# A change to a kernel

A Trainium2 kernel in Tile for eight cores. Each change is traced through the code before it is run; then its result is given, and at the end why.

## The inputs

From the reference program:

~~~python
D_MODEL = 1024
BATCH = 1
SEQ = 1024
DEPTH = 1
HEAD_DIM = 64
N_Q_HEADS = 8
N_KV_HEADS = 2
Q_PER_KV = N_Q_HEADS // N_KV_HEADS
ATTN_WIDTH = N_Q_HEADS * HEAD_DIM
KV_WIDTH = N_KV_HEADS * HEAD_DIM
WINDOW = 128
BLOCK = 128
N_BUCKETS = 32
MAX_DISTANCE = 128
SSM_HEAD_DIM = 64
SSM_HEADS = 8
SSM_GROUPS = 2
HEADS_PER_GROUP = SSM_HEADS // SSM_GROUPS
SSM_WIDTH = SSM_HEADS * SSM_HEAD_DIM
D_STATE = 128
CONV_K = 4
CHUNK = 128
XBC_WIDTH = SSM_WIDTH + 2 * SSM_GROUPS * D_STATE
MIX_WIDTH = ATTN_WIDTH + SSM_WIDTH
IN_WIDTH = ATTN_WIDTH + 2 * KV_WIDTH + SSM_WIDTH + XBC_WIDTH + SSM_HEADS
D_FF = -(-8 * D_MODEL // (3 * 256)) * 256
EPS = 1e-6
kernel_name = "hymba_swa_sink_ssd_adaln_block"
_first_inputs = setup_float32
_narrow_inputs = setup_float32
~~~

The reference program's inputs, by name, type and shape, before any split over the cores:

~~~text
x: bfloat16 [1, 1024, 1024]
c: bfloat16 [1, 1024]
ada_w: bfloat16 [1, 1024, 6144]
ada_b: bfloat16 [1, 6144]
norm1: bfloat16 [1, 1024]
w_in: bfloat16 [1, 1024, 2312]
conv_w: bfloat16 [1, 4, 1024]
conv_b: bfloat16 [1, 1024]
dt_bias: bfloat16 [1, 8]
A_log: bfloat16 [1, 8]
D_skip: bfloat16 [1, 8]
sinks: bfloat16 [1, 8]
attn_out_norm: bfloat16 [1, 512]
ssm_out_norm: bfloat16 [1, 512]
w_o: bfloat16 [1, 1024, 1024]
norm2: bfloat16 [1, 1024]
w_gate_up: bfloat16 [1, 1024, 5632]
w_down: bfloat16 [1, 2816, 1024]
rel_bias: bfloat16 [32, 8]
final_norm: bfloat16 [1024]
~~~

## The kernel

This version passes the check below. Parts that the changes do not touch are left out, as marked.

~~~python
from contextlib import ExitStack
import ml_dtypes
import numpy as np
from concourse import bass, mybir
from concourse.libnrt import (
    TRN2_NUM_CORES_PER_NODE as NODE,
    PhysicalAddress,
    get_dma_mask_from_physical,
    logical_to_physical_core_id,
)
I32 = mybir.dt.int32
BF, F16, F32 = mybir.dt.bfloat16, mybir.dt.float16, mybir.dt.float32
F = mybir.ActivationFunctionType
A = mybir.AluOpType
AX = mybir.AxisListType.X
EPS = 1e-6
NEG = -1.0e30
ALL8 = ("core_a", "core_b", "hbm")
def input_shard_spec():
    return {
        "c": (None, ALL8),
        "ada_w": (None, ALL8, None),
# ... lines 23 to 31 left out
def _bucket(dist):
    n = np.maximum(dist, 0)
    large = 16 + (np.log(np.maximum(n, 1) / 16) / np.log(128 / 16) * 16).astype(np.int32)
    return np.where(n < 16, n, np.minimum(large, 31)).astype(np.int32)
# ... lines 36 to 50 left out
    flags = np.zeros((8, 128, 16), np.float32)
# ... lines 52 to 60 left out
        flags[r] = row
# ... lines 62 to 65 left out
def _phys(lg, n4):
    return logical_to_physical_core_id(lg, n4, trn_type="TRN2")
# ... lines 68 to 73 left out
        def route(rank, base=base, n4=n4, me=me):
            to = _phys(base + rank, n4)
            pa = PhysicalAddress.from_phys(to)
            return dict(pid=pa.pnc, routing_id=pa.rid, dma_engine_mask=get_dma_mask_from_physical(me, to))
        def incoming(rank, base=base, n4=n4, me=me):
            return bin(get_dma_mask_from_physical(_phys(base + rank, n4), me)).count("1")
        yield r, route, incoming
def kernel(tc, ins, outs):
    nc = tc.nc
    V, S, G, T = nc.vector, nc.scalar, nc.gpsimd, nc.tensor
# ... lines 84 to 89 left out
    ins = {k: v[:] for k, v in ins.items()}
    EXPLN, TANH = "natural_log_exp_and_others", "exp_and_others"
    ET = mybir.EngineType
    es = ExitStack()
    with es:
        cp = es.enter_context(tc.sbuf_pool(name="cp", bufs=1))
        wk = es.enter_context(tc.sbuf_pool(name="wk", bufs=2))
        pp = es.enter_context(tc.psum_pool(name="pp", bufs=8))
        dp = es.enter_context(tc.tile_pool(name="dp", bufs=1, space=bass.MemoryType.DRAM))
        def ps(shape, dt=F32, name="ps"):
            return pp.tile(shape, dt, name=name, tag="b")
        def ct(shape, dt, name, tag=None):
            return cp.tile(shape, dt, name=name, tag=tag or name)
        def after(a, *bs):
            for b in bs:
                tc.add_manual_dep(
                    a.ins,
                    b.ins.name,
                    mybir.DependencyInfo(mybir.DependencyClass.Sync, mybir.DependencyReason.DATA),
                    reason="order",
                )
# ... lines 111 to 140 left out
        nc.scalar.dma_start(out=relb[0:32, :], in_=ins["rel_bias"])
        def ld(dst, src, depth=2, gate=None):
            d = nc.sync.dma_start(out=dst, in_=src)
            if len(queue) >= depth:
                after(d, queue[-depth])
            if gate is not None:
                after(d, gate)
            queue.append(d)
# ... lines 149 to 166 left out
        cbx = ins["conv_b"][0, bass.ds(gpar * 256, 256)].rearrange("(u f) -> u f", u=2)
        cbb = ins["conv_b"][0].rearrange("(s f) -> s f", f=256)[2:4, bass.ds(gpar * 128, 128)]
        G.dma_start(out=prB[16:18, :], in_=cbx)
        G.dma_start(out=prB[18:20, :], in_=cbb)
# ... lines 171 to 173 left out
        slow = mats[:, 384:512]
        kz = ct([128, 2, 384], F16, "kz")
        V.memset(kz[:], 0.0)
        eps = ct([128, 1], F32, "eps")
        V.memset(eps[:], EPS)
        ones1 = ct([1, 128], BF, "ones1")
        V.memset(ones1[:], 1.0)
        ones16 = ct([128, 256], F16, "ones16")
        V.memset(ones16[:], 1.0)
        nhalf = ct([128, 4], F32, "nhalf")
        G.memset(nhalf[:], -0.5)
        onesf = ct([128, 128], F32, "onesf")
        V.memset(onesf[:], 1.0)
        def rstd(dst, ms):
            n = ms.shape[-1]
            l = wk.tile([128, 4], F32, name="lnr")
            S.activation(l[:, 0:n], ms, F.Ln, bias=eps[:])
            S.activation(dst, l[:, 0:n], F.Exp, scale=-0.5)
        def rsq(dst, ms):
            G.tensor_tensor(dst, ms, nhalf[:, 0 : ms.shape[-1]], A.pow)
        def sum_eps(dst, src, wgt, scale=1.0):
            j_ = wk.tile([128, 256], BF, name="sj")
            V.tensor_tensor_reduce(j_[:, 0 : src.shape[-1]], src, wgt, scale, EPS, A.mult, A.add, dst)
        ce = ct([128, 1], F32, "ce")
        cond = ct([128, 1], F16, "cond")
        S.activation(ce[:], c_in[:], F.Exp, scale=-1.0)
        hrow = ct([1, 16], BF, "hrow")
        hnames = ("dt_bias", "A_log", "D_skip", "sinks")
        for n in range(2):
            nc.scalar.dma_start(out=hrow[:, 4 * n : 4 * n + 4], in_=ins[hnames[n]])
        V.tensor_scalar(ce[:], ce[:], 1.0, None, A.add)
        V.reciprocal(ce[:], ce[:])
        V.tensor_tensor(cond[:], ce[:], c_in[:], A.mult)
        kzf = kz[:].rearrange("p e f -> p (e f)")
        def warm(*ns):
            p_ = ps([128, 512], name="warm")
            for n in ns:
                T.matmul(p_[:, 0:n], kzf[:, 0:128], kzf[:, 0:n], start=True, stop=True)
        warm(512, 512, 512)
        pm = ps([128, 16], name="pm")
        for j in range(16):
            T.matmul(pm[:, j : j + 1], ada[:, j * 128 : j * 128 + 128], cond[:], start=True, stop=True)
        pf = ps([4, 384], name="pf")
        T.matmul(pf[:], relb[:], oh[:], start=True, stop=True)
        warm(512, 512, 512, 512)
        prC = ct([12, 128], BF, "prC")
# ... lines 220 to 225 left out
        fdr = dp.tile([4, 384], BF, name="fdr")
        sq = ct([128, 1024], BF, "sq")
        sqv = ct([128, 1024], BF, "sqv", "diag")
        ss = ct([128, 4], F32, "ss")
        rs = ct([128, 3], F32, "rs")
        def square_v(dst, src, acc):
            V.tensor_tensor_reduce(dst, src, src, 1.0 / 1024, 0.0, A.mult, A.add, acc)
        square_v(sqv[:], xt[:, 2, :], ss[:, 2:3])
        V.tensor_copy(fb[:], pf[:])
        G.dma_start(out=fdr[:], in_=fb[:])
        id16 = ct([128, 128], F16, "id16")
        G.tensor_copy(id16[:], ident)
        bias = ct([128, 4, 256], BF, "bias")
        fd = fdr[:]
        win_ap = bass.AP(tensor=fd.tensor, offset=fd.offset + 1, ap=[[1, 128], [384, 4], [1, 256]])
        win = ins["w_in"][0].rearrange("(k p) c -> p k c", p=128)
        wx = ct([128, 8, 512], BF, "wx")
        wq = ct([128, 8, 384], BF, "wq")
        wv = ct([128, 8, 64], BF, "wv")
        wz = ct([128, 8, 260], BF, "wz")
        ld(wx[:, :, 0:256], win[:, :, bass.ds(par * 256 + 1280, 256)], 8, gate=m1_ready)
        flags = ct([128, 16], F32, "flags")
        nc.sync.dma_start(out=flags[:], in_=flags_d[bass.ds(pid, 1), :, :].rearrange("o p f -> (o p) f"))
        ld(wz[:, :, 256:260], win[:, :, bass.ds(par * 4 + 2304, 4)], 8)
        ld(wx[:, :, 256:384], win[:, :, bass.ds(par * 128 + 1792, 128)], 8)
        for n in range(2, 4):
            nc.sync.dma_start(out=hrow[:, 4 * n : 4 * n + 4], in_=ins[hnames[n]])
        ld(mats[:, 128:512], mats_d[:, 128:512], 4)
        ld(wq[:, :, 0:256], win[:, :, bass.ds(par * 256, 256)], 4)
        ld(wq[:, :, 256:320], win[:, :, bass.ds(par * 64 + 512, 64)], 4)
        ld(bias[:], win_ap, 4)
        ld(wx[:, :, 384:512], win[:, :, bass.ds(par * 128 + 2048, 128)], 3)
        ld(ada[:, 2048:4096], ins["ada_w"][0, :, 2048:4096], 3)
        ld(ada[:, 4096:6144], ins["ada_w"][0, :, 4096:6144], 3)
        ld(wv[:], win[:, :, bass.ds(par * 64 + 640, 64)], 3)
        blk = ct([8, 2, 512], BF, "blk")
        wo = ct([128, 4, 1024], BF, "wo")
        wov = ins["w_o"][0]
        def load_mid(gate):
            ld(wz[:, :, 0:256], win[:, :, bass.ds(par * 256 + 768, 256)], 3, gate=gate)
            nc.sync.dma_start(out=prC[0:2, :], in_=row(ins["attn_out_norm"], 2))
            nc.sync.dma_start(out=prC[2:4, :], in_=row(ins["ssm_out_norm"], 2))
            nc.sync.dma_start(out=prC[4:12, :], in_=row(ins["norm2"], 8))
            nc.sync.dma_start(out=blk[:].rearrange("p h f -> p (h f)"), in_=blk_d[:, :])
            for f, o in ((2, 512), (3, 640), (0, 0), (1, 128)):
                ld(wo[:, f, :], wov[bass.ds(par * 256 + o, 128), :], 4)
        wgu_in = ins["w_gate_up"][0].rearrange("(k p) c -> p k c", p=128)
        wg = ct([128, 8, 1408], BF, "wg")
        wu = ct([128, 8, 1408], BF, "wu")
        wd = ct([128, 11, 1024], BF, "wd")
        wdv = ins["w_down"][0].rearrange("(t p) d -> p t d", p=128)
        fnb = ct([128, 1024], BF, "fnb")
        fn_ap = ins["final_norm"]
        late_loads = []
        for o, n in ((0, 256), (256, 256), (512, 448), (960, 448)):
            late_loads.append((wg[:, :, o : o + n], wgu_in[:, :, bass.ds(par * 1408 + o, n)]))
            late_loads.append((wu[:, :, o : o + n], wgu_in[:, :, bass.ds(par * 1408 + 2816 + o, n)]))
        for f in range(0, 11, 3):
            n = min(3, 11 - f)
            late_loads.append((wd[:, f : f + n, :], wdv[:, f : f + n, :]))
        late_loads.append((fnb[:], bass.AP(tensor=fn_ap.tensor, offset=fn_ap.offset, ap=[[0, 128], [1, 1024]])))
        late_loads.reverse()
        def load_more(n, gate=None, depth=2):
            for _ in range(min(n, len(late_loads))):
                dst, src = late_loads.pop()
                ld(dst, src, depth, gate=gate)
                gate = None
        ptp = ps([128, 56], BF, "ptp")
        T.transpose(ptp[:], prA[:], mats[0:56, 0:56])
        ptb = ps([128, 20], BF, "ptb")
        T.transpose(ptb[:], prB[:], mats[0:20, 0:20])
        warm(512, 512, 256)
        S.activation(sq[:], xt[:, 1, :], F.Square, scale=1.0 / 32, accum_out=ss[:, 1:2])
        S.activation(sq[:], xt[:, 0, :], F.Square, scale=1.0 / 32, accum_out=ss[:, 0:1])
        pc = ct([128, 56], F32, "pc")
        V.tensor_copy(pc[:], ptp[:])
        pcb = ct([128, 20], F32, "pcb")
        V.tensor_copy(pcb[:], ptb[:])
        diag = ct([128, 20, 128], BF, "diag")
        def taps(u, e=V):
            for k in range(5):
                c_ = 16 + u if k == 4 else 2 * k + u if u < 2 else 6 + 2 * k + u
                e.tensor_scalar(diag[:, 4 * k + u, :], ident, pcb[:, c_ : c_ + 1], 0.5, A.mult, A.mult)
        mod = ct([128, 48], F32, "mod")
        a1 = ct([128, 8], F32, "a1")
        V.tensor_reduce(mod[:, 0:16], ag1[:].rearrange("p r j -> p j r"), AX, A.add)
        V.tensor_tensor(mod[:, 0:16], mod[:, 0:16], pc[:, 0:16], A.add)
        rstd(rs[:], ss[:, 0:3])
        dgx = ct([128, 3, 128], F16, "dgx")
        for t in (1, 2):
            V.tensor_scalar(dgx[:, t, :], ident, rs[:, t : t + 1], None, A.mult)
        S.activation(dgx[:, 0, :], ident, F.Copy, scale=rs[:, 0:1])
        V.scalar_tensor_tensor(a1[:], mod[:, 8:16], 1.0, pc[:, 48:56], A.add, A.mult)
        triuf = ct([128, 128], F32, "triuf")
        taps(0, G)
        taps(1, G)
        G.tensor_copy(triuf[:], triu)
        taps(2, G)
        hT = ct([128, 8, 384], F16, "hT")
        pxt = []
        for k in range(8):
            p_ = ps([128, 384], name="pxt")
            for t in (1, 2, 0):
                o = t * 128
                T.matmul(p_[:, o : o + 128], xt[:, t, k * 128 : k * 128 + 128], dgx[:, t, :], start=True, stop=True)
            pxt.append(p_)
        for k in range(8):
            if k % 2 == 0:
                V.tensor_scalar(hT[:, k, :], pxt[k][:], a1[:, k : k + 1], mod[:, k : k + 1], A.mult, A.add)
            else:
                S.activation(hT[:, k, :], pxt[k][:], F.Identity, bias=mod[:, k : k + 1], scale=a1[:, k : k + 1])
        def b2(ap):
            return ap.unsqueeze(1).to_broadcast([128, 2, 4])
        def jr(ap):
            return ap.rearrange("p (j r) -> p j r", r=4)
        def b64(ap, n=4):
            return ap.unsqueeze(2).to_broadcast([128, n, 64])
        def hv(ap):
            return ap.rearrange("p (r d) -> p r d", d=64)
        qT = ct([128, 2, 256], F16, "qT")
        at = [{}, {}]
        pk = {}
        def kproj_mm(k0, k1):
            if k0 == 0:
                pk[0] = ps([128, 384], name="pk")
            for k in range(k0, k1):
                T.matmul(pk[0][:], wq[:, k, 256:384], hT[:, k, :], start=k == 0, stop=k == 7)
        def kproj_out():
            S.activation(kz[0:64, 0, :], pk[0][0:64, :], F.Copy)
            S.activation(kz[64:128, 1, :], pk[0][64:128, :], F.Copy)
        def qproj(j):
            pq = [ps([128, 128], name="pq") for _ in range(2)]
            at[j]["pq"] = pq
            for u in range(2):
                for k in range(8):
                    T.matmul(
                        pq[u][:],
                        wq[:, k, u * 128 : u * 128 + 128],
                        hT[:, k, 128 + j * 128 : 256 + j * 128],
                        start=k == 0,
                        stop=k == 7,
                    )
        def qproj_out(j):
            pq = at[j]["pq"]
            for u in range(2):
                S.activation(qT[:, u, j * 128 : j * 128 + 128], pq[u][:], F.Copy, scale=0.125)
        bias0 = ct([128, 4, 256], BF, "bias0")
        sb = ct([128, 4, 256], F32, "sb")
        xbT = ct([128, 4, 264], F16, "xbT")
        px = {}
        def x_mm(u, k):
            T.matmul(px[u][:], wx[:, k, u * 128 : u * 128 + 128], hT[:, k, 125:384], start=k == 0, stop=k == 7)
        def x_out(u, e=V):
            if e is S:
                S.activation(xbT[:, u, 0:3], px[u][:, 0:3], F.Copy, scale=flags[:, 1:2])
                S.activation(xbT[:, u, 3:259], px[u][:, 3:259], F.Copy)
            else:
                V.tensor_scalar(xbT[:, u, 0:3], px[u][:, 0:3], flags[:, 1:2], None, A.mult)
                V.tensor_copy(xbT[:, u, 3:259], px[u][:, 3:259])
        ya = ct([128, 2, 256], F16, "ya")
        ssA = ct([128, 2], F32, "ssA")
        def scores(j):
            a = at[j]
            a["nm"] = wk.tile([128, 4], F32, name="nm")
            a["esk"] = wk.tile([128, 4], F32, name="esk")
            a["rsum"] = wk.tile([128, 4], F32, name="rsum")
            a["s"] = []
            for u in range(2):
                p_ = ps([128, 2, 256], name="pscore")
                a["s"].append(p_)
                for e in range(2):
                    h = 2 * u + e
                    T.matmul(
                        p_[:, e, :],
                        qT[:, u, j * 128 : j * 128 + 128],
                        kz[:, e, j * 128 : j * 128 + 256],
                        start=True,
                        stop=True,
                    )
        def rowmax_u(j, u):
            a = at[j]
            for e in range(2):
                h = 2 * u + e
                b_ = (bias0, bias)[j][:, h, ::-1]
                V.tensor_tensor_reduce(
                    sb[:, h, :], a["s"][u][:, e, :], b_, -1.0, nsnk[:, h : h + 1], A.add, A.min, a["nm"][:, h : h + 1]
                )
        def rowmax_fin(j, u):
            a = at[j]
            h = slice(2 * u, 2 * u + 2)
            V.tensor_tensor(a["esk"][:, h], snk[:, h], a["nm"][:, h], A.add)
        def probs_u(j, u):
            rowmax_u(j, u)
            rowmax_fin(j, u)
            probs(j, 2 * u, 2 * u + 2)
        def probs(j, h0=0, h1=4):
            a = at[j]
            if h0 == 0:
                a["P"] = wk.tile([128, 4, 256], F16, name="Pm", tag="a")
            for h in range(h0, h1):
                S.activation(
                    a["P"][:, h, :],
                    sb[:, h, :],
                    F.Exp,
                    scale=-1.0,
                    bias=a["nm"][:, h : h + 1],
                    accum_out=a["rsum"][:, h : h + 1],
# ... lines 433 to 435 left out
        def ptrans(j):
            a = at[j]
            ppt = ps([128, 4, 128], F16, "ppt")
            ppt2 = ps([128, 4, 128], F16, "ppt")
            for h in range(4):
                for s_ in range(2):
                    T.transpose(
                        (ppt, ppt2)[h // 2][:, 2 * (h % 2) + s_, :], a["P"][:, h, s_ * 128 : s_ * 128 + 128], id16[:]
                    )
            a["ppt"] = ppt, ppt2
        def ptcopy(j):
            a = at[j]
            a["PT"] = wk.tile([128, 8, 128], F16, name="PT", tag="b")
            V.tensor_copy(a["PT"][:, 0:4, :], a["ppt"][0][:])
            S.activation(a["PT"][:, 4:8, :], a["ppt"][1][:], F.Copy)
            V.tensor_tensor(a["rsum"][:], a["rsum"][:], a["esk"][:], A.add)
            V.reciprocal(a["rsum"][:], a["rsum"][:])
        def pvalue(j):
            a = at[j]
            po = ps([128, 4, 64], name="po")
            for h in range(4):
                for s_ in range(2):
                    T.matmul(po[:, h, :], a["PT"][:, 2 * h + s_, :], vt[:, j + s_, :], start=s_ == 0, stop=s_ == 1)
            V.tensor_tensor(hv(ya[:, j, :]), po[:], b64(a["rsum"][:]), A.mult)
            sj = wk.tile([128, 256], BF, name="sj")
            at[j]["ss_ready"] = S.activation(sj[:], ya[:, j, :], F.Square, scale=512 ** -0.5, accum_out=ssA[:, j : j + 1])
            s_ = sem()
            n_ = cc.remote_dma_broadcast_einops(agA[:, j, :], ssA[:, j : j + 1], remote_sem=s_, repeat="R p f -> S p (R f)")
            cc.wait_inc(s_, n_, acquire=[agA[:, j, :]])
        ltd = ct([128, 2, 2, 4, 128], BF, "ltd")
        def decay_ops(j, n0, n1):
            for n in range(n0, n1):
                for hl, r in ((n // 4, n % 4),):
                    d = (dtA, dlo)[hl]
                    sc = d[:, 4 * j + r : 4 * j + r + 1]
                    if j:
                        S.activation(ltd[:, j, hl, r, :], triu, F.Copy, scale=sc)
                    else:
                        G.tensor_scalar(ltd[:, j, hl, r, :], triu, sc, None, A.mult)
        xcT = ct([128, 4, 256], BF, "xcT")
        cv = {}
        def conv_mm(u):
            pcv = ps([128, 256], name="pcv")
            cv[u] = pcv
            T.matmul(pcv[:], diag[:, 16 + u, :], ones16[:], start=True, stop=False)
            for k in (3, 2, 1, 0):
                T.matmul(pcv[:], diag[:, 4 * k + u, :], xbT[:, u, k : k + 256], start=False, stop=k == 0)
        def conv_act(u):
            th = wk.tile([128, 256], F32, name="th", tag="c")
            S.activation(th[:], cv[u][:], F.Tanh)
            V.scalar_tensor_tensor(xcT[:, u, :], th[:], 1.0, cv[u][:], A.add, A.mult)
        def mod2_send():
            pm2 = ps([128, 32], name="pm2")
            for j in range(32):
                T.matmul(pm2[:, j : j + 1], ada[:, 2048 + j * 128 : 2176 + j * 128], cond[:], start=True, stop=True)
            m2 = ct([128, 32], F32, "m2")
            at[0]["m2"] = S.activation(m2[:], pm2[:], F.Copy)
            s_ = sem()
            n2 = cc.remote_dma_broadcast_einops(ag2[:], m2[:], remote_sem=s_, repeat="R p f -> S p R f")
            cc.wait_inc(s_, n2, acquire=[ag2[:]])
        g16 = ct([128, 32], F16, "g16")
        red = ct([128, 2, 32], F32, "red")
        def mod2_recv():
            V.tensor_reduce(red[:, 0, :], ag2[:].rearrange("p r j -> p j r"), AX, A.add)
            G.tensor_tensor(mod[:, 16:48], red[:, 0, :], pc[:, 16:48], A.add)
            G.tensor_copy(g16[:, 0:8], mod[:, 16:24])
        def mod2_rest():
            G.tensor_copy(g16[:, 24:32], mod[:, 24:32])
            G.tensor_scalar(red[:, 1, 0:8], mod[:, 32:40], 1.0, None, A.add)
            G.tensor_tensor(g16[:, 16:24], red[:, 1, 0:8], pcn[:, 4:12], A.mult)
            G.tensor_scalar(g16[:, 8:16], mod[:, 40:48], 0.5, None, A.mult)
        sh8 = ct([8, 128], F16, "sh8")
        def shift_rows():
            pg = ps([8, 128], F16, name="psh")
            T.transpose(pg[:], g16[:, 24:32], id16[:])
            S.activation(sh8[:], pg[:], F.Copy)
        def spread_h(n, hf, dst, later=False):
            pg = ps([128, 512], name="pg")
            for j in range(4):
                c_ = n * 8 + hf * 4 + j
                T.matmul(
                    pg[:, j * 128 : j * 128 + 128],
                    g16[:, c_ : c_ + 1].to_broadcast([128, 128]),
                    id16[:],
                    start=True,
                    stop=True,
                )
            def copy():
                S.activation(dst[:, hf * 512 : hf * 512 + 512], pg[:], F.Copy)
            if later:
                return copy
            copy()
        mid2 = ct([128, 7, 256], BF, "mid2")
        xdt, xdec, Br = mid2[:, 0:2], mid2[:, 2:5], mid2[:, 5].rearrange("p (j f) -> p j f", j=2)
        xr = ct([128, 2, 256], BF, "xr")
        flat2 = lambda ap: ap.rearrange("p j f -> p (j f)")
        zs = ct([128, 2, 256], F32, "zs")
        def zproj(j, pz=None):
            if pz is None:
                pz = ps([128, 256], name="pz")
            for k in range(8):
                T.matmul(pz[:, 0:256], hT[:, k, 128 + j * 128 : 256 + j * 128], wz[:, k, 0:256], start=k == 0, stop=k == 7)
            return pz
        def zsilu(j, src):
            zsilu_s(j, src)
            zsilu_v(j, src)
        def zsilu_s(j, src):
            at[j]["zth"] = wk.tile([128, 256], F16, name="zth")
            S.activation(at[j]["zth"][:], src, F.Tanh, scale=0.5)
        def zsilu_v(j, src):
            th = at[j]["zth"]
            V.scalar_tensor_tensor(zs[:, j, :], th[:], 1.0, src, A.add, A.mult)
        mid = ct([128, 3, 1024], BF, "mid", "wx")
        W = mid[:, 0].rearrange("p (j r f) -> p j r f", j=2, r=4)
        mst = mid[:, 1:3].rearrange("p j f -> p (j f)")[:, 0:1536].rearrange("p (j q f) -> p j q f", j=2, q=3)
        def ssd_mats_mm(j):
            pb = ps([128, 4, 128], name="pb")
            for hl in range(2):
                T.matmul(
                    pb[:].rearrange("p r f -> p (r f)"),
                    slow,
                    ltd[:, j, hl].rearrange("p r f -> p (r f)"),
                    start=hl == 0,
                    stop=hl == 1,
                )
            return pb
        def ssd_mats_exp(j, pb):
            L = wk.tile([128, 4, 128], BF, name="L", tag="b")
            S.activation(L[:], pb[:], F.Exp)
            at[j]["L"] = L
        def ssd_mats(j):
            ssd_mats_exp(j, ssd_mats_mm(j))
        def ssd_cb(j):
            cs = slice(j * 128, j * 128 + 128)
            pcb_ = ps([128, 128], name="pcb")
            T.matmul(pcb_[:], xcT[:, 2, cs], xcT[:, 3, cs], start=True, stop=True)
            at[j]["cb"] = pcb_
        def ssd_w(j):
            cbm = wk.tile([128, 128], BF, name="cbm")
            V.tensor_tensor(cbm[:], at[j]["cb"][:], triu, A.mult)
            V.tensor_tensor(W[:, j], at[j]["L"][:], cbm[:].unsqueeze(1).to_broadcast([128, 4, 128]), A.mult)
        def ssd_y(j):
            py = ps([128, 256], name="py")
            for r in range(4):
                o = slice(r * 64, r * 64 + 64)
                T.matmul(py[:, o], W[:, j, r, :], xdt[:, j, o], start=True, stop=False)
                T.matmul(py[:, o], dI[:, r, :], xr[:, j, o], start=False, stop=True)
            at[j]["py"] = py
        wts = ct([128, 2, 3, 4], F32, "wts")
        De = ct([128, 3, 4], F32, "De")
        agDq = agD[:].rearrange("p (q g) f -> p q g f", g=2)
        fl4 = lambda c_: flags[:, c_ : c_ + 3].unsqueeze(2).to_broadcast([128, 3, 4])
        def carry_weights():
            G.tensor_tensor(De[:], agDq[:, 0:3, bass.ds(gpar, 1), :].rearrange("p q g f -> p q (g f)"), fl4(2), A.mult)
            G.tensor_tensor(De[:], De[:], fl4(5), A.add)
            G.tensor_copy(wts[:, 0], fl4(2))
            G.tensor_tensor(wts[:, 0, 1, :], wts[:, 0, 1, :], De[:, 2, :], A.mult)
            G.tensor_tensor(De[:, 1, :], De[:, 1, :], De[:, 2, :], A.mult)
            G.tensor_tensor(wts[:, 0, 0, :], wts[:, 0, 0, :], De[:, 1, :], A.mult)
            G.tensor_tensor(wts[:, 1], wts[:, 0], cd[:, 0, :].unsqueeze(1).to_broadcast([128, 3, 4]), A.mult)
        yT = ct([128, 2, 4, 128], BF, "yT")
        agTq = agT[:].rearrange("p (q g) f -> p q g f", g=2)
        def carry(j):
            m_ = mst[:, j].rearrange("p q (r d) -> p q r d", d=64)
            src = agTq[:, 0:3, bass.ds(vpar, 1), :].rearrange("p q g (r d) -> p q (g r) d", d=64)
            V.tensor_tensor(m_, src, wts[:, j].unsqueeze(3).to_broadcast([128, 3, 4, 64]), A.mult)
        def state_out(j):
            cs = slice(j * 128, j * 128 + 128)
            pyo = ps([128, 256], name="pyo")
            at[j]["pyo"] = pyo
            if j:
                T.matmul(pyo[:], xcT[:, 3, cs], S0[:], start=True, stop=False)
            for q in range(3):
                T.matmul(pyo[:], xcT[:, 3, cs], mst[:, j, q, :], start=(q == 0 and j == 0), stop=q == 2)
        def mix_gate(j, between=None):
            pyo = at[j]["pyo"]
            yg = wk.tile([128, 256], F32, name="yg", tag="c")
            at[j]["yg"] = yg
            V.tensor_tensor(hv(yg[:]), hv(pyo[:]), b64(ecd[:, 4 * j : 4 * j + 4]), A.mult)
            V.tensor_tensor(yg[:], at[j]["py"][:], yg[:], A.add)
            if between is not None:
                between()
            V.tensor_tensor(yg[:], yg[:], zs[:, j, :], A.mult)
        def attn_stat(j):
            ra = wk.tile([128, 1], F32, name="ra")
            at[j]["ra"] = ra
            sum_eps(ra[:], agA[:, j, :], flags[:, 8:16])
            rsq(ra[:], ra[:])
        def attn_dg(j):
            ra = at[j]["ra"]
            dg = wk.tile([128, 128], F16, name="dg")
            V.tensor_scalar(dg[:], id16[:], ra[:], None, A.mult)
            at[j]["dg"] = dg
        def mix_norm(j, between=None):
            yg = at[j]["yg"]
            rr = wk.tile([128, 1], F32, name="rr")
            sum_eps(rr[:], yg[:], yg[:], 1.0 / 1024)
            rsq(rr[:], rr[:])
            if between is not None:
                between()
            yn = wk.tile([128, 256], F16, name="yns")
            V.tensor_scalar(yn[:], yg[:], rr[:], None, A.mult)
            at[j]["yn"] = yn
        def mix_stat(j):
            yg = at[j]["yg"]
            rab = wk.tile([128, 2], F32, name="rab")
            at[j]["rab"] = rab
            sum_eps(rab[:, 1:2], yg[:], yg[:], 1.0 / 1024)
            sum_eps(rab[:, 0:1], agA[:, j, :], flags[:, 8:16])
            rsq(rab[:], rab[:])
        def mix_apply(j):
            yg, rab = at[j]["yg"], at[j]["rab"]
            yn = wk.tile([128, 256], F16, name="yns")
            V.tensor_scalar(yn[:], yg[:], rab[:, 1:2], None, A.mult)
            at[j]["yn"] = yn
            dg = wk.tile([128, 128], F16, name="dg")
            V.tensor_scalar(dg[:], id16[:], rab[:, 0:1], None, A.mult)
            at[j]["dg"] = dg
        def mix_alloc(j):
            at[j]["pt"] = ps([128, 2, 128], F16, "pty"), ps([128, 2, 128], name="pty")
        def mix_t(j):
            yn, dg = at[j]["yn"], at[j]["dg"]
            pt, pt2 = at[j]["pt"]
            for u in range(2):
                T.transpose(pt[:, u, :], yn[:, u * 128 : u * 128 + 128], id16[:])
            for u in range(2):
                T.matmul(pt2[:, u, :], ya[:, j, u * 128 : u * 128 + 128], dg[:], start=True, stop=True)
            for u in range(2):
                V.tensor_scalar(yT[:, j, 2 + u, :], pt[:, u, :], pcn[:, 2 + u : 3 + u], None, A.mult)
            for u in range(2):
                S.activation(yT[:, j, u, :], pt2[:, u, :], F.Copy, scale=pcn[:, u : u + 1])
        tx_ready = {}
        PARTS = [[(0, 512), (512, 768), (768, 1024)], [(0, 512), (512, 1024)]]
        def w_out_part(j, n):
            lo, hi = PARTS[j][n]
            p_ = ps([128, 512], name="pw")
            v = p_[:, 0 : hi - lo]
            for f in (2, 3, 0, 1):
                T.matmul(v, yT[:, j, f, :], wo[:, f, lo:hi], start=f == 2, stop=f == 1)
            tx_ready[j, n] = V.tensor_tensor(tx[j][:, lo:hi], v, gb[:, 0, lo:hi], A.mult)
            return p_
        def swap(dst, src, cuts):
            ss_ = [sem() for _ in cuts]
            for r, route, incoming in _arms(tc, [ET.Pool]):
                to = route(r ^ 1)
                for s_, (a, b) in zip(ss_, cuts):
                    cc.remote_dma(dst[:, a:b], src[:, a:b], remote_sem=s_, **to)
            for s_, (a, b) in zip(ss_, cuts):
                cc.wait_inc(s_, 16, acquire=[dst[:, a:b]], expected_ns=2000)
# ... lines 685 to 688 left out
        HALVES = [(0, 512), (512, 1024)]
        CUTS = [(0, 512), (512, 832), (832, 1024)]
        def add_own(dst, a, b, lo, hi, e=V):
            e.tensor_tensor(dst[:, lo:hi], a[:, lo:hi], b[:, lo:hi], A.add)
        def shift_start(j):
            fin[j]["pt"] = []
            for hf in range(2):
                pt = ps([128, 4, 128], name="pth")
                if j == 0:
                    T.matmul(pt[:].rearrange("p k f -> p (k f)"), sh8[:], blk[:, hf, :], start=True, stop=False)
                fin[j]["pt"].append(pt)
        hs = [slice(0, 512), slice(512, 1024)]
        def ffn_in(j):
            s2 = wk.tile([128, 3], F32, name="s2")
            x1a = wk.tile([128, 1024], BF, name="x1a", tag="a")
            fin[j]["x1a"] = x1a
            r1 = wk.tile([128, 1], F32, name="r1f")
# ... lines 706 to 717 left out
        def ffn_dg(j):
            dg = wk.tile([128, 128], F16, name="dg")
            V.tensor_scalar(dg[:], id16[:], fin[j]["r1"][:], None, A.mult)
            fin[j]["dg"] = dg
        def ffn_in2(j):
            dg, x1a = fin[j]["dg"], fin[j]["x1a"]
            rows = slice(j * 128, j * 128 + 128)
            for hf in range(2):
                pt = fin[j]["pt"][hf]
                for k_ in range(4):
                    c_ = slice((hf * 4 + k_) * 128, (hf * 4 + k_) * 128 + 128)
                    T.matmul(pt[:, k_, :], x1a[:, c_], dg[:], start=j == 1, stop=j == 1 or k_ == 3)
                if j and not hf:
                    sh = mod[:, 24:28].unsqueeze(2).to_broadcast([128, 4, 128])
                    V.tensor_tensor(h2T[:, 0:4, rows], pt[:], sh, A.add)
                elif j:
                    for k_ in range(4):
                        S.activation(h2T[:, 4 + k_, rows], pt[:, k_, :], F.Identity, bias=mod[:, 28 + k_ : 29 + k_])
                elif hf:
                    V.tensor_copy(h2T[:, 4:8, rows], pt[:])
                else:
                    S.activation(h2T[:, 0:4, rows], pt[:], F.Copy)
        up = {}
        def up_mm(j, i0):
            rows = slice(j * 128, j * 128 + 128)
            pgu = ps([128, 2, 2, 128], name="pgu")
            up[j, i0] = pgu
            for i in range(min(2, 11 - i0)):
                for w_, wt in ((0, wg), (1, wu)):
                    for k in range(8):
                        T.matmul(
                            pgu[:, w_, i, :],
                            wt[:, k, (i0 + i) * 128 : (i0 + i) * 128 + 128],
                            h2T[:, k, rows],
                            start=k == 0,
                            stop=k == 7,
                        )
        def up_act(j, i0):
            rows = slice(j * 128, j * 128 + 128)
            n = min(2, 11 - i0)
            pgu = up[j, i0]
            sg = wk.tile([128, 2, 128], F32, name="sg", tag="c")
            S.activation(sg[:, 0:n, :], pgu[:, 0, 0:n, :], F.Tanh, scale=0.5)
            V.scalar_tensor_tensor(sg[:, 0:n, :], sg[:, 0:n, :], 1.0, pgu[:, 0, 0:n, :], A.add, A.mult)
            V.tensor_tensor(actT[:, i0 : i0 + n, rows], sg[:, 0:n, :], pgu[:, 1, 0:n, :], A.mult)
        def ffn_up(j, i0):
            up_mm(j, i0)
            up_act(j, i0)
        def ffn_down(j, a, b):
            p_ = ps([128, 512], name="pd")
            for f in range(11):
                T.matmul(p_[:, 0 : b - a], actT[:, f, j * 128 : j * 128 + 128], wd[:, f, a:b], start=f == 0, stop=f == 10)
            V.tensor_tensor(td[:, j, a:b], p_[:, 0 : b - a], gb[:, 1, a:b], A.mult)
        def down0_mm(f0, f1):
            for f in range(f0, f1):
                for hf in range(2):
                    T.matmul(down0[hf][:], actT[:, f, 0:128], wd[:, f, hs[hf]], start=f == 0, stop=f == 10)
        def down0_out():
            for hf in range(2):
                V.tensor_tensor(td[:, 0, hs[hf]], down0[hf][:], gb[:, 1, hs[hf]], A.mult)
        def final_start(j, cuts):
            fin[j]["s2"] = wk.tile([128, 4], F32, name="s2")
            fin[j]["xf"] = wk.tile([128, 1024], BF, name="xf", tag="a")
        def final_sum(j, cuts, n):
            a, b = cuts[n]
            V.tensor_tensor(x1[:, j, a:b], x1[:, j, a:b], rx2[:, j, a:b], A.add)
            acc = fin[j]["s2"][:, n : n + 1]
            if b - a < 256:
                square_v(sq[:, a:b], x1[:, j, a:b], acc)
            else:
                S.activation(sq[:, a:b], x1[:, j, a:b], F.Square, scale=1.0 / 32, accum_out=acc)
        def final_scale(j, cuts, n):
            a, b = cuts[n]
            V.tensor_tensor(fin[j]["xf"][:, a:b], x1[:, j, a:b], fnb[:, a:b], A.mult)
        def final(j, cuts, between=None):
            n = len(cuts)
            r1 = wk.tile([128, 1], F32, name="r1f")
            sum_eps(r1[:], fin[j]["s2"][:, 0:n], onesf[:, 0:n])
            if between is not None:
                between()
            rsq(r1[:], r1[:])
            for n_, o in enumerate((vpar * 512, 512 - vpar * 512)):
                V.tensor_scalar(yo[:, j, n_, :], fin[j]["xf"][:, bass.ds(o, 512)], r1[:], None, A.mult)
# ... lines 801 to 816 left out
            px[u] = ps([128, 259], name="px")
        def dt_mm(k):
            for j in range(2):
                T.matmul(
                    pdt[:, 4 * j : 4 * j + 4],
                    hT[:, k, 128 + j * 128 : 256 + j * 128],
                    wz[:, k, 256:260],
                    start=k == 0 and j == 0,
                    stop=k == 7 and j == 1,
                )
        phb = ps([128, 16], name="phb")
        hb = ct([128, 16], F32, "hb")
        steps = [dt_mm, lambda k: x_mm(0, k), lambda k: x_mm(1, k)]
        for s_ in range(8):
            for a, step in enumerate(steps):
# ... lines 832 to 834 left out
            if s_ == 5:
                T.matmul(phb[:], ones1[:], hrow[:], start=True, stop=True)
        V.tensor_copy(hb[:], phb[:])
        dtb, alg, dsk, snk = (hb[:, 4 * n : 4 * n + 4] for n in range(4))
        nsnk = ct([128, 4], F32, "nsnk")
        ea = ct([128, 4], F32, "ea")
        S.activation(ea[:], alg, F.Exp)
        px[2] = ps([128, 259], name="px")
        for k in range(8):
            x_mm(2, k)
        dtr = ct([128, 8], F32, "dtr")
        V.tensor_tensor(jr(dtr[:]), jr(pdt[:]), b2(dtb), A.add)
        ax = ct([128, 8], F32, "ax")
        V.scalar_tensor_tensor(ax[:], dtr[:], -1.0, dtr[:], A.mult, A.max)
        S.activation(ax[:], ax[:], F.Exp, scale=-1.0)
        x_out(0)
        S.activation(ax[:], ax[:], F.Ln, bias=1.0)
        S.preload_act_table_set(TANH)
        x_out(1)
        dt_ = ct([128, 8], F32, "dt_")
        V.scalar_tensor_tensor(dt_[:], dtr[:], 0.0, ax[:], A.max, A.add)
        dtA = ct([128, 8], F32, "dtA")
        V.scalar_tensor_tensor(jr(dtA[:]), jr(dt_[:]), -1.0, b2(ea[:]), A.mult, A.mult)
        conv_mm(0)
        pa = ps([128, 16], name="pa")
        T.matmul(pa[:, 0:8], triuf[:], dtA[:], start=True, stop=True)
        T.matmul(pa[:, 8:16], onesf[:], dtA[:], start=True, stop=True)
        x_out(2)
        acs = ct([128, 16], F32, "acs")
        V.tensor_copy(acs[:], pa[:])
        dec = ct([128, 12], F32, "dec")
        V.tensor_tensor(dec[:, 4:12], acs[:, 8:16], acs[:, 0:8], A.subtract)
        V.tensor_tensor(dec[:, 0:4], dec[:, 4:8], acs[:, 12:16], A.add)
        conv_mm(1)
        ecd = ct([128, 16], F32, "ecd")
        S.activation(ecd[:], acs[:], F.Exp)
        cd = jr(ecd[:, 8:16])
        conv_act(0)
        Dp = ct([128, 4], F32, "Dp")
        V.tensor_tensor(Dp[:], cd[:, 0, :], cd[:, 1, :], A.mult)
# ... lines 875 to 877 left out
        S.activation(dec[:], dec[:], F.Exp)
        V.tensor_copy(wq[:, :, 320:384], wq[:, :, 256:320])
        conv_mm(2)
        conv_act(1)
        dtd = ct([128, 12], F32, "dtd")
        V.tensor_tensor(dtd[:, 0:4], dec[:, 0:4], dt_[:, 0:4], A.mult)
        V.tensor_tensor(dtd[:, 4:8], dec[:, 8:12], dt_[:, 4:8], A.mult)
        conv_act(2)
        dI = ct([128, 4, 128], BF, "dI")
        for r in range(4):
            S.activation(dI[:, r, :], ident, F.Copy, scale=dsk[:, r : r + 1])
        dbf = ct([128, 8], BF, "dbf")
        dlo = ct([128, 8], F32, "dlo")
# ... lines 891 to 895 left out
        for u in range(2):
            for j in range(2):
                T.transpose(ptx[:, j, u * 128 : u * 128 + 128], xcT[:, u, j * 128 : j * 128 + 128], ident)
        px_v = hv(ptx[:].rearrange("p j f -> p (j f)"))
        V.tensor_tensor(hv(flat2(xdec[:, 0:2, :])), px_v, b64(dtd[:, 0:8], 8), A.mult)
        V.tensor_tensor(hv(flat2(xdt)), px_v, b64(dt_[:], 8), A.mult)
        kproj_mm(0, 4)
        ptB = ps([128, 2, 128], BF, "ptB")
        for j in range(2):
            T.transpose(ptB[:, j, :], xcT[:, 2, j * 128 : j * 128 + 128], ident)
        S.activation(Br, ptB[:], F.Copy)
        kproj_mm(4, 8)
        pT = ps([128, 256], name="pT")
        for j in range(2):
# ... lines 910 to 914 left out
        cc.wait_inc(s_, nT, acquire=[agT[:]])
        decay_ops(0, 4, 8)
        carry_weights()
        kproj_out()
        qproj(0)
        qproj_out(0)
        S.activation(xr[:], ptx[:], F.Copy)
        decay_ops(1, 0, 2)
        V.tensor_scalar(nsnk[:], snk, -1.0, None, A.mult)
        V.tensor_scalar(bias0[:, :, 128:256], bias[:, :, 128:256], flags[:, 0:1], None, A.add)
        load_mid(Tm_ready)
        load_more(1, None, 4)
        scores(0)
        taps(3)
        probs_u(0, 0)
        probs_u(0, 1)
        px[3] = ps([128, 259], name="px")
        for k in range(8):
            x_mm(3, k)
        x_out(3)
        mid = ct([128, 3, 1024], BF, "mid", "wx")
        W = mid[:, 0].rearrange("p (j r f) -> p j r f", j=2, r=4)
        mst = mid[:, 1:3].rearrange("p j f -> p (j f)")[:, 0:1536].rearrange("p (j q f) -> p j q f", j=2, q=3)
        carry(0)
        pb = ssd_mats_mm(0)
        vt = ct([128, 3, 64], F16, "vt")
        pv = ps([128, 3, 64], name="pv")
        for t in range(3):
            for k in range(8):
                T.matmul(pv[:, t, :], hT[:, k, t * 128 : t * 128 + 128], wv[:, k, :], start=k == 0, stop=k == 7)
        conv_mm(3)
        conv_act(3)
        ssd_mats_exp(0, pb)
        S.activation(vt[:], pv[:], F.Copy)
        ptrans(0)
        ptcopy(0)
        zproj_out = zproj(0)
        ssd_cb(0)
        ssd_w(0)
        zsilu_s(0, zproj_out[:])
        decay_ops(1, 2, 5)
        pvalue(0)
        state_out(0)
        ssd_y(0)
        mix_gate(0, lambda: zsilu_v(0, zproj_out[:]))
        mod2_send()
        decay_ops(1, 5, 8)
        pn = ps([128, 12], BF, "pn")
        T.transpose(pn[:], prC[:], mats[0:12, 0:12])
        pcn = ct([128, 12], F32, "pcn")
        load_more(3, at[0]["m2"])
        qproj(1)
        qproj_out(1)
        pz1 = zproj(1)
        late = ct([128, 6, 1024], BF, "late", "ada")
        td, yo = late[:, 0:2], late[:, 2:4].rearrange("p j (h f) -> p j h f", h=2)
        a2b = late[:, 4].bitcast(F16)
        tx = {0: late[:, 5], 1: late[:, 3]}
        gb = ct([128, 2, 1024], F16, "gb", "diag")
        mix_stat(0)
        mod2_recv()
        V.tensor_copy(pcn[:], pn[:])
        V.tensor_scalar(pcn[:, 2:4], pcn[:, 2:4], 0.5, None, A.mult)
        V.tensor_tensor(dtd[:, 8:12], dec[:, 4:8], dt_[:, 0:4], A.mult)
        mod2_rest()
        zsilu_s(1, pz1[:])
        mix_apply(0)
        zsilu_v(1, pz1[:])
        mix_alloc(0)
        mix_t(0)
        V.tensor_tensor(hv(xdec[:, 2, :]), hv(xr[:, 0, :]), b64(dtd[:, 8:12]), A.mult)
        carry(1)
        spread_h(0, 0, gb[:, 0])
        spread_h(0, 1, gb[:, 0])
        w_out_part(0, 0)
        shift_rows()
        spread_h(2, 0, a2b)
        w_out_part(0, 1)
        w_out_part(0, 2)
        spread_h(2, 1, a2b)
        swap(rx[:, 0], tx[0], PARTS[0])
        load_more(99, tx_ready[0, 1])
        add_own(xs[0], xt[:, 1], tx[0], *PARTS[0][2], G)
        for lo, hi in PARTS[0][0:2]:
            add_own(xs[0], xt[:, 1], tx[0], lo, hi)
        h2T = ct([128, 8, 256], F16, "h2T", "wq")
        actT = ct([128, 11, 256], BF, "actT", "hT")
        ffn_in(0)
        ssd_mats(1)
        scores(1)
        shift_start(0)
        ffn_dg(0)
        rowmax_u(1, 0)
        pS = ps([128, 256], name="pS")
        T.matmul(pS[:], Br[:, 0, :], xdec[:, 2, :], start=True, stop=True)
        S0 = ct([128, 256], BF, "S0")
        S.activation(S0[:], pS[:], F.Copy)
        ssd_cb(1)
        spread_h(1, 0, gb[:, 1])
        gb1_copy = spread_h(1, 1, gb[:, 1], True)
        ffn_in2(0)
        state_out(1)
        gb1_copy()
        rowmax_fin(1, 0)
        rowmax_u(1, 1)
        rowmax_fin(1, 1)
        probs(1)
        up_mm(0, 0)
        ssd_w(1)
        up_act(0, 0)
        up_mm(0, 2)
        ssd_y(1)
        ptrans(1)
        mix_gate(1)
        up_act(0, 2)
        ptcopy(1)
        up_mm(0, 4)
        pvalue(1)
        mix_norm(1)
        up_act(0, 4)
        up_mm(0, 6)
        up_act(0, 6)
        attn_stat(1)
        attn_dg(1)
        up_mm(0, 8)
        mix_alloc(1)
        mix_t(1)
        up_act(0, 8)
        up_mm(0, 10)
        for n in range(2):
            w_out_part(1, n)
        up_act(0, 10)
        swap(rx[:, 1], tx[1], PARTS[1])
# ... lines 1048 to 1088 left out
~~~

## The check

Each version is built for the chip and then run in the instruction-level simulator with its race detector on. The run must end, and the outputs must be finite and agree with the reference within bounds. A version can fail by a data race, a semaphore race, a deadlock, NaN or inf, wrong values, a read of memory that it has not written, or a refusal by the build. The simulator fills memory that was never written with NaN and refuses most reads of bytes that still belong to an earlier tile. Tile gives a tile its slot at its first write; tiles of one tag take their slots in the order in which the code first writes them, while other ready work may be reordered; a deadlock over slots is found when the kernel is built.

## Change 1, to the kernel above

~~~diff
--- before.py
+++ after.py
@@ -345,14 +345,14 @@
         qT = ct([128, 2, 256], F16, "qT")
         at = [{}, {}]
         pk = {}
-        def kproj_mm(k0, k1):
+        def kproj_mm(k0, k1, a=0, b=256):
             if k0 == 0:
-                pk[0] = ps([128, 384], name="pk")
+                pk[a] = ps([128, 256], name="pk")[:, 0 : b - a]
             for k in range(k0, k1):
-                T.matmul(pk[0][:], wq[:, k, 256:384], hT[:, k, :], start=k == 0, stop=k == 7)
-        def kproj_out():
-            S.activation(kz[0:64, 0, :], pk[0][0:64, :], F.Copy)
-            S.activation(kz[64:128, 1, :], pk[0][64:128, :], F.Copy)
+                T.matmul(pk[a], wq[:, k, 256:384], hT[:, k, a:b], start=k == 0, stop=k == 7)
+        def kproj_out(a=0, b=256):
+            S.activation(kz[0:64, 0, a:b], pk[a][0:64, :], F.Copy)
+            S.activation(kz[64:128, 1, a:b], pk[a][64:128, :], F.Copy)
         def qproj(j):
             pq = [ps([128, 128], name="pq") for _ in range(2)]
             at[j]["pq"] = pq
@@ -373,15 +373,13 @@
         sb = ct([128, 4, 256], F32, "sb")
         xbT = ct([128, 4, 264], F16, "xbT")
         px = {}
-        def x_mm(u, k):
-            T.matmul(px[u][:], wx[:, k, u * 128 : u * 128 + 128], hT[:, k, 125:384], start=k == 0, stop=k == 7)
-        def x_out(u, e=V):
-            if e is S:
-                S.activation(xbT[:, u, 0:3], px[u][:, 0:3], F.Copy, scale=flags[:, 1:2])
-                S.activation(xbT[:, u, 3:259], px[u][:, 3:259], F.Copy)
-            else:
+        def x_mm(u, k, a=0, b=259):
+            T.matmul(px[u][:, a:b], wx[:, k, u * 128 : u * 128 + 128], hT[:, k, 125 + a : 125 + b], start=k == 0, stop=k == 7)
+        def x_out(u, a=0, b=259):
+            if a == 0:
                 V.tensor_scalar(xbT[:, u, 0:3], px[u][:, 0:3], flags[:, 1:2], None, A.mult)
-                V.tensor_copy(xbT[:, u, 3:259], px[u][:, 3:259])
+                a = 3
+            V.tensor_copy(xbT[:, u, a:b], px[u][:, a:b])
         ya = ct([128, 2, 256], F16, "ya")
         ssA = ct([128, 2], F32, "ssA")
         def scores(j):
@@ -474,16 +472,16 @@
                         G.tensor_scalar(ltd[:, j, hl, r, :], triu, sc, None, A.mult)
         xcT = ct([128, 4, 256], BF, "xcT")
         cv = {}
-        def conv_mm(u):
-            pcv = ps([128, 256], name="pcv")
+        def conv_mm(u, a=0, b=256):
+            pcv = ps([128, 256], name="pcv")[:, 0 : b - a]
             cv[u] = pcv
-            T.matmul(pcv[:], diag[:, 16 + u, :], ones16[:], start=True, stop=False)
+            T.matmul(pcv, diag[:, 16 + u, :], ones16[:, a:b], start=True, stop=False)
             for k in (3, 2, 1, 0):
-                T.matmul(pcv[:], diag[:, 4 * k + u, :], xbT[:, u, k : k + 256], start=False, stop=k == 0)
-        def conv_act(u):
+                T.matmul(pcv, diag[:, 4 * k + u, :], xbT[:, u, a + k : b + k], start=False, stop=k == 0)
+        def conv_act(u, a=0, b=256):
             th = wk.tile([128, 256], F32, name="th", tag="c")
-            S.activation(th[:], cv[u][:], F.Tanh)
-            V.scalar_tensor_tensor(xcT[:, u, :], th[:], 1.0, cv[u][:], A.add, A.mult)
+            S.activation(th[:, a:b], cv[u], F.Tanh)
+            V.scalar_tensor_tensor(xcT[:, u, a:b], th[:, a:b], 1.0, cv[u], A.add, A.mult)
         def mod2_send():
             pm2 = ps([128, 32], name="pm2")
             for j in range(32):
@@ -930,22 +928,25 @@
         probs_u(0, 1)
         px[3] = ps([128, 259], name="px")
         for k in range(8):
-            x_mm(3, k)
-        x_out(3)
+            x_mm(3, k, 0, 131)
+        x_out(3, 0, 131)
         mid = ct([128, 3, 1024], BF, "mid", "wx")
         W = mid[:, 0].rearrange("p (j r f) -> p j r f", j=2, r=4)
         mst = mid[:, 1:3].rearrange("p j f -> p (j f)")[:, 0:1536].rearrange("p (j q f) -> p j q f", j=2, q=3)
         carry(0)
         pb = ssd_mats_mm(0)
         vt = ct([128, 3, 64], F16, "vt")
-        pv = ps([128, 3, 64], name="pv")
-        for t in range(3):
-            for k in range(8):
-                T.matmul(pv[:, t, :], hT[:, k, t * 128 : t * 128 + 128], wv[:, k, :], start=k == 0, stop=k == 7)
-        conv_mm(3)
-        conv_act(3)
+        def vproj(t0, t1):
+            pv = ps([128, 3, 64], name="pv")[:, t0:t1, :]
+            for t in range(t0, t1):
+                for k in range(8):
+                    T.matmul(pv[:, t - t0, :], hT[:, k, t * 128 : t * 128 + 128], wv[:, k, :], start=k == 0, stop=k == 7)
+            return pv
+        pv = vproj(0, 2)
+        conv_mm(3, 0, 128)
+        conv_act(3, 0, 128)
         ssd_mats_exp(0, pb)
-        S.activation(vt[:], pv[:], F.Copy)
+        S.activation(vt[:, 0:2, :], pv, F.Copy)
         ptrans(0)
         ptcopy(0)
         zproj_out = zproj(0)
@@ -965,7 +966,13 @@
         load_more(3, at[0]["m2"])
         qproj(1)
         qproj_out(1)
-        pz1 = zproj(1)
+        kproj_mm(0, 8, 256, 384)
+        kproj_out(256, 384)
+        px[3] = ps([128, 259], name="px")
+        for k in range(8):
+            x_mm(3, k, 131, 259)
+        pv = vproj(2, 3)
+        S.activation(vt[:, 2:3, :], pv, F.Copy)
         late = ct([128, 6, 1024], BF, "late", "ada")
         td, yo = late[:, 0:2], late[:, 2:4].rearrange("p j (h f) -> p j h f", h=2)
         a2b = late[:, 4].bitcast(F16)
@@ -977,9 +984,8 @@
         V.tensor_scalar(pcn[:, 2:4], pcn[:, 2:4], 0.5, None, A.mult)
         V.tensor_tensor(dtd[:, 8:12], dec[:, 4:8], dt_[:, 0:4], A.mult)
         mod2_rest()
-        zsilu_s(1, pz1[:])
+        x_out(3, 131, 259)
         mix_apply(0)
-        zsilu_v(1, pz1[:])
         mix_alloc(0)
         mix_t(0)
         V.tensor_tensor(hv(xdec[:, 2, :]), hv(xr[:, 0, :]), b64(dtd[:, 8:12]), A.mult)
@@ -987,10 +993,10 @@
         spread_h(0, 0, gb[:, 0])
         spread_h(0, 1, gb[:, 0])
         w_out_part(0, 0)
+        w_out_part(0, 1)
+        w_out_part(0, 2)
         shift_rows()
         spread_h(2, 0, a2b)
-        w_out_part(0, 1)
-        w_out_part(0, 2)
         spread_h(2, 1, a2b)
         swap(rx[:, 0], tx[0], PARTS[0])
         load_more(99, tx_ready[0, 1])
@@ -1005,16 +1011,20 @@
         shift_start(0)
         ffn_dg(0)
         rowmax_u(1, 0)
+        conv_mm(3, 128, 256)
         pS = ps([128, 256], name="pS")
         T.matmul(pS[:], Br[:, 0, :], xdec[:, 2, :], start=True, stop=True)
         S0 = ct([128, 256], BF, "S0")
         S.activation(S0[:], pS[:], F.Copy)
-        ssd_cb(1)
         spread_h(1, 0, gb[:, 1])
         gb1_copy = spread_h(1, 1, gb[:, 1], True)
+        pz1 = zproj(1)
         ffn_in2(0)
+        conv_act(3, 128, 256)
+        ssd_cb(1)
         state_out(1)
         gb1_copy()
+        zsilu(1, pz1[:])
         rowmax_fin(1, 0)
         rowmax_u(1, 1)
         rowmax_fin(1, 1)
~~~

### Trace

1. The hunks, in order.
 - `kproj_mm`/`kproj_out` gain a column range. `pk[a]` becomes a slice of a [128,256] PSUM tile, tag "b" (8 slots).
 - `x_mm`/`x_out` gain a range over `px[u]` and `xbT`. The ScalarE branch goes.
 - `conv_mm`/`conv_act` gain a range over `pcv`, `ones16`, `xbT`, `th`, `xcT`.
 - `x_mm(3, ...)` now does columns 0:131 before `carry(0)`. `vproj(0, 2)` and the first halves of `conv_mm(3)`/`conv_act(3)` follow.
 - After `qproj_out(1)`: K columns 256:384, a new `px[3]`, `x_mm(3, k, 131, 259)` and `vproj(2, 3)`. `zproj(1)` leaves.
 - `x_out(3, 131, 259)` replaces `zsilu_s(1)`; `zsilu_v(1)` leaves.
 - `w_out_part(0, 1)` and `(0, 2)` move ahead of `shift_rows`.
 - `conv_mm(3, 128, 256)`, `zproj(1)`, `conv_act(3, 128, 256)`, `ssd_cb(1)` and `zsilu(1)` go into the block around `ffn_in2(0)`.

2. K projection. `kproj_mm(0, 4)` sets `pk[0]` with width 256, and `kproj_mm(4, 8)` continues it with `start` only at k=0 and `stop` at k=7. The later call `kproj_mm(0, 8, 256, 384)` sets `pk[256]` with width 128. `scores(0)` reads `kz[:, e, 0:256]`, which the first `kproj_out()` writes. `scores(1)` reads 128:384, and its upper half comes from `kproj_out(256, 384)`, ahead of `scores(1)`. The output widths match hT's 0:256 and 256:384. `wq` shares a tag with `h2T`, but `h2T` is first written in `ffn_in2(0)`, after these reads. Sound.

3. x and convolution ranges for u=3. `conv_mm(3, 0, 128)` reads `xbT[:, 3, k:128+k]` for k=3..0, so columns 0..130. `x_out(3, 0, 131)` writes 0:3 through the flag and 3:131 by copy. The second half reads 128..258. Columns 128..130 come from the first part and 131..258 from `x_out(3, 131, 259)`, which stands earlier in the code. For u=0..2 the defaults give the old ranges. `ssd_cb(0)` reads `xcT[:, 3, 0:128]`, written by the first `conv_act`; `ssd_cb(1)` and `state_out(1)` come after the second. All bytes are written before being read.

4. V. `pvalue(0)` reads `vt[:, 0]` and `vt[:, 1]`, both from `vproj(0, 2)`. `pvalue(1)` reads 1 and 2, and 2 is copied before. `pv[:, t - t0, :]` gives index 0 for t=2. That closes it.

5. Shared tags: do the delayed reads hold a slot that a later tile needs? The pool `cp` has `bufs=1`, and `ct` uses `tag or name`. So `wx = ct([128, 8, 512], BF, "wx")` and `mid = ct([128, 3, 1024], BF, "mid", "wx")` share one slot. `mid` takes it at its first write, which must wait until every access of `wx` is done. Which line first writes `mid`? `carry(0)`: `V.tensor_tensor(m_, src, ...)` with `m_ = mst[:, j]`, a view of `mid[:, 1:3]`. The other early writer is `ssd_w(0)`, through `W[:, j]`, also in `mid`.

6. Which line last reads `wx`? Before the change, `x_mm(3, k)` stood just above `mid = ct(...)`, so all reads of `wx` preceded `carry(0)` in the code. Now `x_mm(3, k, 131, 259)` reads `wx[:, k, 384:512]` after `qproj_out(1)`, well after `carry(0)`. So `carry(0)` must wait for these eight matmuls. Can they be moved ahead of it as ready work? Their operands `wx` and `hT` are available early. Their output is a fresh `px[3] = ps([128, 259])`, tag "b".

7. PSUM tag "b" tiles in order of first write, from `carry(0)` to that `px[3]`: `pb`, `pv`, `pcv`, `ppt`, `ppt`, `pz`, `pcb`, `po`, `pyo`, `py`, `pm2`, `pn`, two `pq`, `pk`, `px`. Tiles of one tag are first written in code order, so `px[3]` cannot be written before `pyo`. What does the first write of `pyo` need? `state_out(0)`: `T.matmul(pyo[:], xcT[:, 3, cs], mst[:, j, q, :], start=(q == 0 and j == 0), ...)`. For j=0, q=0 this reads `mst[:, 0, 0, :]`, written only by `carry(0)`.

8. The cycle follows. `carry(0)` waits for `wx` to be released. The release waits for `x_mm(3, k, 131, 259)`. That waits for its slot behind `pyo`. `pyo` waits for `mst` from `carry(0)`. `py` gives a second loop: `ssd_y(0)` reads `W[:, 0]`, and `ssd_w(0)` cannot write `W` either. The number of free slots does not matter, because the order of first writes closes the cycle, not a shortage of banks. No left-out line lies between `carry(0)` and this `px[3]`.

9. Could the double definition of `mid` open the cycle? The first `mid` stands among the helpers, and `W` and `mst` are rebound before `carry(0)`. The helpers read the variables when they are called, so only the second tile is written. It still shares the slot of `wx`, whose handle is not replaced; `x_mm` reads the original weights. The cycle stands.

10. The tag "diag" raises the same question: `diag` is read by `conv_mm(3, 128, 256)`, and `gb` is first written by the copy in `spread_h(0, 0, gb[:, 0])`, earlier in the code. Until `diag` is released, the two `pg` tiles for `gb` and the three `pw` tiles stay held (`w_out_part` multiplies by `gb`): 5 slots. `pth` takes two more, which stay held until `ffn_in2(0)`, whose input presumably hangs on the swap (part of `ffn_in` is left out). The `pscore` tiles can be freed by `rowmax_u`, which needs no `gb`. That makes 7, and `pcv` would be the eighth. It may just fit if `rowmax_u(1, 1)` is drawn forward, so no second cycle is certain here.

11. Remaining places. `ada` is last read in `mod2_send`, before `late` is written. `zproj(1)` reads `hT` before `up_act(0, 0)` writes `actT` into that slot. `zsilu(1)` writes `zs[:, 1]` before `mix_gate(1)` reads it. Tag "c" gets one more `th` after `yg` of j=0, whose readers end in `mix_apply(0)`. Each `px[3]` accumulation has its own tile, and two live tiles never share a bank. The new operands keep engines already allowed there: VectorE and ScalarE read PSUM, which the Trainium skill's PSUM page permits.

12. Weighing. The ranges and values are consistent, so wrong values are not expected. The moved `x_mm` makes a slot cycle between `wx`/`mid` and the order of PSUM tiles, and it holds on every schedule, since it rests only on data dependences and first-write order. The `diag`/`gb` overlap is a tighter, merely possible fault. The forecast is a deadlock over slots, found when the kernel is built, before any simulation.

Verdict before the run: it deadlocks (chance of passing: 4 in 100).

### Result

The version deadlocked.

~~~text
concourse.bass_interp.DeadlockException: Deadlock detected!
Tile mid_584 (needed by I-585, InstTensorTensor from kernel.py::599) is waiting for a slot of tag 'wx' of pool 'cp' (bufs=1); all of that tag's slots are held by wx_215.
If the tiles on a line above must be live at the same time, raise bufs= for their tag or give some of them another tag.
Core 0, ins I-615, InstTensorScalarPtr from kernel.py::484 deadlocked waiting for instruction I-585, InstTensorTensor from kernel.py::599 to start in instruction I-615
Core 0, ins I-630, InstTensorCopy from kernel.py::447 deadlocked waiting for instruction I-615, InstTensorScalarPtr from kernel.py::484 to start in instruction I-630
Core 0, ins I-632, InstTensorTensor from kernel.py::449 deadlocked waiting for instruction I-630, InstTensorCopy from kernel.py::447 to start in instruction I-632
Core 0, ins I-633, InstReciprocal from kernel.py::450 deadlocked waiting for instruction I-632, InstTensorTensor from kernel.py::449 to complete in instruction I-633
Core 0, ins I-644, InstMatmult from kernel.py::569 deadlocked waiting for instruction I-615, InstTensorScalarPtr from kernel.py::484 to complete in instruction I-644
Core 0, ins I-646, InstTensorTensor from kernel.py::573 deadlocked waiting for instruction I-644, InstMatmult from kernel.py::569 to complete in instruction I-646
Core 0, ins I-646, InstTensorTensor from kernel.py::573 deadlocked waiting for instruction I-633, InstReciprocal from kernel.py::450 to start in instruction I-646
Core 0, ins I-647, InstTensorTensor from kernel.py::574 deadlocked waiting for instruction I-646, InstTensorTensor from kernel.py::573 to complete in instruction I-647
Core 0, ins I-654, InstMatmult from kernel.py::456 deadlocked waiting for instruction I-630, InstTensorCopy from kernel.py::447 to complete in instruction I-654
Core 0, ins I-654, InstMatmult from kernel.py::456 deadlocked wait
~~~

## Trying a fix

Steps 5 to 8 found it: `mid_584`, needed by I-585 in `carry`, waits for `wx_215`, still held for the late `x_mm(3, k, 131, 259)`. Splitting off u=3's weights frees `wx` without more bytes. Step 10's `diag`/`gb` overlap is the same slip, mended alike. The message is cut.

~~~diff
--- before.py
+++ after.py
@@ -240,5 +240,6 @@
         win_ap = bass.AP(tensor=fd.tensor, offset=fd.offset + 1, ap=[[1, 128], [384, 4], [1, 256]])
         win = ins["w_in"][0].rearrange("(k p) c -> p k c", p=128)
-        wx = ct([128, 8, 512], BF, "wx")
+        wx = ct([128, 8, 384], BF, "wx")
+        wx3 = ct([128, 8, 128], BF, "wx3")
         wq = ct([128, 8, 384], BF, "wq")
         wv = ct([128, 8, 64], BF, "wv")
@@ -255,5 +256,5 @@
         ld(wq[:, :, 256:320], win[:, :, bass.ds(par * 64 + 512, 64)], 4)
         ld(bias[:], win_ap, 4)
-        ld(wx[:, :, 384:512], win[:, :, bass.ds(par * 128 + 2048, 128)], 3)
+        ld(wx3[:], win[:, :, bass.ds(par * 128 + 2048, 128)], 3)
         ld(ada[:, 2048:4096], ins["ada_w"][0, :, 2048:4096], 3)
         ld(ada[:, 4096:6144], ins["ada_w"][0, :, 4096:6144], 3)
@@ -302,9 +303,12 @@
         pcb = ct([128, 20], F32, "pcb")
         V.tensor_copy(pcb[:], ptb[:])
-        diag = ct([128, 20, 128], BF, "diag")
+        diag = ct([128, 15, 128], BF, "diag")
+        diag3 = ct([128, 5, 128], BF, "diag3")
+        def tap(k, u):
+            return diag3[:, k, :] if u == 3 else diag[:, 3 * k + u, :]
         def taps(u, e=V):
             for k in range(5):
                 c_ = 16 + u if k == 4 else 2 * k + u if u < 2 else 6 + 2 * k + u
-                e.tensor_scalar(diag[:, 4 * k + u, :], ident, pcb[:, c_ : c_ + 1], 0.5, A.mult, A.mult)
+                e.tensor_scalar(tap(k, u), ident, pcb[:, c_ : c_ + 1], 0.5, A.mult, A.mult)
         mod = ct([128, 48], F32, "mod")
         a1 = ct([128, 8], F32, "a1")
@@ -375,5 +379,6 @@
         px = {}
         def x_mm(u, k, a=0, b=259):
-            T.matmul(px[u][:, a:b], wx[:, k, u * 128 : u * 128 + 128], hT[:, k, 125 + a : 125 + b], start=k == 0, stop=k == 7)
+            w_ = wx3[:, k, :] if u == 3 else wx[:, k, u * 128 : u * 128 + 128]
+            T.matmul(px[u][:, a:b], w_, hT[:, k, 125 + a : 125 + b], start=k == 0, stop=k == 7)
         def x_out(u, a=0, b=259):
             if a == 0:
@@ -476,7 +481,7 @@
             pcv = ps([128, 256], name="pcv")[:, 0 : b - a]
             cv[u] = pcv
-            T.matmul(pcv, diag[:, 16 + u, :], ones16[:, a:b], start=True, stop=False)
+            T.matmul(pcv, tap(4, u), ones16[:, a:b], start=True, stop=False)
             for k in (3, 2, 1, 0):
-                T.matmul(pcv, diag[:, 4 * k + u, :], xbT[:, u, a + k : b + k], start=False, stop=k == 0)
+                T.matmul(pcv, tap(k, u), xbT[:, u, a + k : b + k], start=False, stop=k == 0)
         def conv_act(u, a=0, b=256):
             th = wk.tile([128, 256], F32, name="th", tag="c")
~~~

The last reads of `wx` and `diag` are now for u=2, before `carry(0)` and the first write of `gb`, so both slots free in time. `wx` shrinks to the 6144 bytes of `mid`, and `wx3` takes the 2048 saved. The `diag` slot falls to the 4096 bytes of `gb` while `diag3` adds 1280, a net 256 bytes per partition. Left are the SBUF total, an unseen use of the split columns, and another cycle over PSUM slots; none seems likely. Chance of passing: 83 in 100.

The patched version passed the check.

The run confirms that separate tiles for the weights and taps of u=3 end the deadlock over slots; the patched version was not run on a chip. The patch cures the fault, adds no order and keeps the whole change, at a net cost of 256 bytes per partition. The `diag3` hunks were not run apart from the `wx3` hunks, so neither their need nor the `diag`/`gb` cycle is proven. The printed code shows no further place to mend.

## Why change 1 failed

The deciding rule, which the message bears out: a tile takes its slot at its first write, and on a one-slot tag that write waits until its predecessor's last access. Before the change all of `x_mm(3, k)` preceded `carry(0)` in the code, so the tile `wx` had no reads left when `mid` took its place.

On a chip. The build stops while the instructions are being ordered, so no program exists and nothing reaches a chip.

The trace in hindsight. The forecast was right, and for the right cause. Steps 6 to 8 decided it, and the sixteen PSUM tiles of step 7 recount correctly.

Step 10 leaned on the partly left-out `ffn_in` and on the guess that `rowmax_u(1, 1)` is drawn forward. If both `rowmax_u` calls of j=1 stay behind the stalled `w_out_part` multiplies, two `pscore` tiles join the seven, making nine against eight slots even before `pcv`; if only `rowmax_u(1, 1)` stays, one joins and `pcv` would be the ninth. The runs do not settle that possible `diag`/`gb` cycle. The patched version lacks it, because the late `conv_mm(3, 128, 256)` reads `diag3`, which shares its slot with no other printed tile.

To carry over. When part of a computation is moved later, find the tile that reuses the slot of each operand it reads, and check that this tile's first write still follows the moved read. If it does not, trace whether anything that the moved read waits for depends on that write, such as its operands or, as here, the slot of its output through the order of first writes.
